# A change to a kernel

A Trainium2 kernel in Tile for eight cores. Each change is traced through the code before it is run; then its result is given, and at the end why.

## The inputs

From the reference program:

~~~python
D_MODEL = 1024
BATCH = 1
SEQ = 256
DEPTH = 1
MOBA_HEADS = 8
MOBA_HEAD_DIM = 64
MOBA_WIDTH = MOBA_HEADS * MOBA_HEAD_DIM
MOBA_BLOCK = 256
MOBA_TOPK = 3
MOBA_QCHUNK = 16
HGRN_HEADS = 4
HGRN_EXPAND = 128
HGRN_HEAD_DIM = 128
HGRN_WIDTH = HGRN_HEADS * HGRN_EXPAND
HGRN_CHUNK = 64
IN_SIZES = (MOBA_WIDTH, MOBA_WIDTH, MOBA_WIDTH,
            HGRN_WIDTH, HGRN_WIDTH, HGRN_WIDTH, HGRN_WIDTH,
            D_MODEL, D_MODEL)
IN_COLS = sum(IN_SIZES)
PEER_HEADS = 8
PEER_NKEYS = 128
PEER_EXPERTS = PEER_NKEYS * PEER_NKEYS
PEER_KEY_DIM = 128
PEER_HALF = PEER_KEY_DIM // 2
PEER_TOPK = 16
PEER_TOKEN_CHUNK = 512
DEEPNORM_ALPHA = (2.0 * DEPTH) ** 0.25
DEEPNORM_BETA = (8.0 * DEPTH) ** -0.25
LN_EPS = 1e-5
RMS_EPS = 1e-6
kernel_name = "hybrid_moba_hgrn2_peer_deepnorm_adaln"
F32 = jnp.float32
_drawn_inputs = setup_float32
def setup_float32(seed: int = 0) -> dict:
    key = jax.random.key(0)
    ks = jax.random.split(key, 20)
    D, L = D_MODEL, DEPTH
    n = jax.random.normal
    return {
        'x': n(ks[0], (BATCH, SEQ, D), F32),
        'c': n(ks[1], (BATCH, D), F32),
        'w_ada': n(ks[2], (L, D, 6 * D), F32) * (0.5 * D ** -0.5),
        'b_ada': n(ks[3], (L, 6 * D), F32) * 0.01,
        'w_in': n(ks[4], (L, D, IN_COLS), F32) * D ** -0.5,
        'w_branch_a': n(ks[5], (L, MOBA_WIDTH, D), F32) * (MOBA_WIDTH ** -0.5 * DEEPNORM_BETA),
        'w_branch_b': n(ks[6], (L, HGRN_WIDTH, D), F32) * (HGRN_WIDTH ** -0.5 * DEEPNORM_BETA),
        'w_out': n(ks[7], (L, D, D), F32) * (D ** -0.5 * DEEPNORM_BETA),
        'hgrn_lb': 1.0 + 0.1 * n(ks[8], (L + 1, HGRN_WIDTH), F32),
        'hgrn_norm_g': 1.0 + 0.01 * n(ks[9], (L, HGRN_WIDTH), F32),
        'ln1_g': 1.0 + 0.01 * n(ks[10], (L, D), F32),
        'ln1_b': 0.01 * n(ks[11], (L, D), F32),
        'peer_wq': n(ks[12], (L, D, PEER_HEADS * PEER_KEY_DIM), F32) * D ** -0.5,
        'peer_subkeys': n(ks[13], (L, PEER_HEADS, 2, PEER_NKEYS, PEER_HALF), F32) * PEER_HALF ** -0.5,
        'peer_u': n(ks[14], (L, PEER_EXPERTS, D), F32) * D ** -0.5,
        'peer_v': n(ks[15], (L, PEER_EXPERTS, D), F32) * DEEPNORM_BETA,
        'ln2_g': 1.0 + 0.01 * n(ks[16], (L, D), F32),
        'ln2_b': 0.01 * n(ks[17], (L, D), F32),
    }
def setup_float32(seed=0):
    import zlib
    import numpy as np
    out = dict(_drawn_inputs(seed))
    spreads = {}
    factors = {'b_ada': 5.304,
     'hgrn_lb': 23.841,
     'hgrn_norm_g': 200.0,
     'ln1_g': 66.909,
     'ln1_b': 66.349,
     'ln2_g': 194.414,
     'ln2_b': 188.271,
     'w_branch_a': 2.78}
    for name, (base, spread) in spreads.items():
        noise = np.random.default_rng([zlib.crc32(name.encode()), seed]).standard_normal(out[name].shape)
        drawn = base * np.exp(spread * noise) if base else spread * noise
        out[name] = __import__('jax').numpy.asarray(drawn.astype(out[name].dtype))
    for name, factor in factors.items():
        out[name] = (out[name] * factor).astype(out[name].dtype)
    return out
def setup_inputs():
    return {k: jnp.asarray(v).astype(jnp.bfloat16) for k, v in setup_float32(0).items()}
~~~

## The kernel

This version passes the check below. Parts that the changes do not touch are left out, as marked.

~~~python
import numpy as np
import ml_dtypes
import concourse.bass as bass
import concourse.tile as tile
from concourse import mybir
from concourse.kernels.custom_comms.mesh import (
    tile_mesh_allgather_device,
    tile_mesh_alltoall_device,
    tile_mesh_reducescatter_device,
)
ACT = mybir.ActivationFunctionType
OP = mybir.AluOpType
AX = mybir.AxisListType
BF = mybir.dt.bfloat16
F32 = mybir.dt.float32
U32 = mybir.dt.uint32
G = [list(range(8))]
ALPHA = 2.0 ** 0.25
NOSYNC = mybir.DependencyInfo(mybir.DependencyClass.NoSync, mybir.DependencyReason.DATA)
SYNC = mybir.DependencyInfo(mybir.DependencyClass.Sync, mybir.DependencyReason.DATA)
ALL = ("core_a", "core_b", "hbm")
SEGLEN = [16, 8, 5, 4, 3, 2, 2, 2] + [1] * 8
ENG = {mybir.EngineType.PE, mybir.EngineType.SP, mybir.EngineType.Activation, mybir.EngineType.DVE, mybir.EngineType.Pool}
GR = ((0, 16), (16, 8), (24, 8))
START = [int(v) for v in np.concatenate([[0], np.cumsum(SEGLEN)[:-1]])]
NC_ = sum(SEGLEN)
def input_shard_spec():
    return {
        "c": (None, ALL),
        "w_ada": (None, ALL, None),
        "w_branch_a": (None, None, ALL),
        "w_branch_b": (None, None, ALL),
        "w_out": (None, None, ALL),
        "hgrn_lb": (None, ("core_a", "core_b")),
        "hgrn_norm_g": (None, ALL),
        "peer_u": (None, ALL, None),
        "peer_v": (None, ALL, None),
    }
def _consts():
    c = np.zeros((128, 3, 128), np.float32)
    c[:, 0] = np.eye(128)
    c[:, 1] = np.arange(128)[None, :]
    s = np.arange(128)[:, None]
    t = np.arange(128)[None, :]
    c[:, 2] = ((s // 64) == (t // 64)) & (s <= t)
    d = np.zeros((128, 3, 16), np.float32)
    d[:, 0] = np.asarray(START)[None]
    d[:, 1] = np.asarray([0] + SEGLEN[:-1])[None]
    d[:, 2] = np.arange(16)[None]
    bias = np.zeros((8, 128, 384), np.float32)
    q = np.arange(128)[:, None]
    for h in range(8):
        sl = 2.0 ** -(h + 1)
# ... lines 54 to 60 left out
def kernel(tc, ins, outs):
    nc = tc.nc
    V, S, P, T = nc.vector, nc.scalar, nc.gpsimd, nc.tensor
    cst_np, bias_np, sel_np = _consts()
    sel_d = nc.inline_tensor(sel_np, name="sel_np")
    cst_d = nc.inline_tensor(cst_np, name="cst_np")
    bias_d = nc.inline_tensor(bias_np, name="bias_np")
    with tc.sbuf_pool(name="sb", bufs=1) as sb, \
            tc.sbuf_pool(name="us", bufs=6) as us, \
            tc.sbuf_pool(name="wk", bufs=2) as wk, \
            tc.psum_pool(name="pt", bufs=2) as pt, \
            tc.psum_pool(name="pm", bufs=2) as pm, \
            tc.psum_pool(name="pa", bufs=4) as pa, \
            tc.manual_schedule(engines=ENG):
        def st(name, shape, dt=F32, tag=None):
            return sb.tile(shape, dt, name=name, tag=tag or name)
        def tr():
            return pt.tile([128, 1024], BF, name="trp", tag="tr")
        def mm():
            return pm.tile([128, 512], F32, name="mmp", tag="mm")
        def acc():
            return pa.tile([128, 512], F32, name="accp", tag="acc")
        cT = st("cT", [128, 1], BF)
        nc.sync.dma_start(out=cT[:], in_=ins["c"][0:1, :].rearrange("a p -> p a"))
        wada = st("wada", [128, 6144], BF, "big12")
        S.dma_start(out=wada[:, 0:2048], in_=ins["w_ada"][0, :, 0:2048])
        xn = st("xn", [128, 2, 1024], BF)
        nc.sync.dma_start(out=xn[:], in_=ins["x"][0].rearrange("(a p) d -> p a d", p=128))
        cst = st("cst", [128, 432], BF)
        S.dma_start(out=cst[:], in_=cst_d[:, :])
        S.preload_act_table_set("natural_log_exp_and_others")
        pid = nc.sync.partition_id()
        ident = cst[:, 0:128]
        iota = cst[:, 128:256]
        hmask = cst[:, 256:384]
        k3c = cst[:, 384:432].rearrange("p (n a) -> p n a", n=3)
        ones = st("ones", [128, 128], BF)
        V.memset(ones[:], 1.0)
        prm = [st("prm%d" % i, [n, 128], BF) for i, n in enumerate((64, 32))]
        for t in prm:
            V.memset(t[:], 0.0)
# ... lines 102 to 107 left out
        rst = st("rst", [128, 256])
        V.memset(rst[:], 1.0)
        V.memset(rst[:].rearrange("p (n t) -> p n t", n=4)[:, :, 0:1], 0.0)
        bulk = []
        def dep(later, earlier):
            tc.add_manual_dep(later.ins, earlier.ins.name, SYNC, reason="load order")
        def bload(out, in_, depth=5):
            i = nc.sync.dma_start(out=out, in_=in_)
            if len(bulk) >= depth:
                dep(i, bulk[-depth])
            bulk.append(i)
            return i
        win = st("win", [128, 8, 960], BF, "big15")
        wsrc = ins["w_in"][0]
        def wload(col, off, n):
            bload(win[:, :, col:col + n], wsrc[:, bass.ds(off, n)].rearrange("(k p) n -> p k n", p=128))
# ... lines 124 to 127 left out
        def hload(kh, col, off, depth=4):
            bload(win[:, 4 * kh:4 * kh + 4, col:col + 128],
                  wsrc[512 * kh:512 * kh + 512, bass.ds(off, 128)].rearrange("(k p) n -> p k n", p=128), depth)
# ... lines 131 to 143 left out
        bias = st("bias", [128, 384], BF)
        bload(bias[:], bias_d[bass.ds(p128, 128), :])
        for i, nm in enumerate(("ln1_g", "ln1_b", "ln2_g", "ln2_b")):
# ... lines 147 to 149 left out
        wab = st("wab", [128, 8, 128], BF)
# ... lines 151 to 156 left out
        sel = st("sel", [128, 8])
        bload(sel[:], sel_d[bass.ds(p128, 128), :])
        wout = st("wout", [128, 8, 128], BF)
        bload(wout[:], ins["w_out"][0].rearrange("(k p) n -> p k n", p=128), 3)
        usrc = ins["peer_u"][0].rearrange("(l p) d -> p l d", p=128)
        uns = []
        def uload(l):
            un = us.tile([128, 1024], BF, name="un")
            bload(un[:], usrc[:, l, :], 3)
            uns.append(un)
        for l in range(8):
            uload(l)
        sk = st("sk", [128, 8, 128], BF)
        bload(sk[:], ins["peer_subkeys"][0].rearrange("h p n d -> n h p d"), 3)
        wq = st("wq", [128, 8, 1024], BF, "big16")
        wqsrc = ins["peer_wq"][0].rearrange("(k p) n -> p k n", p=128)
        for k in range(8):
            bload(wq[:, k, :], wqsrc[:, k, :], 3)
        for l in range(8, 16):
            uload(l)
        bload(wada[:, 5120:6144], ins["w_ada"][0, :, 5120:6144], 3)
        vt = st("vt", [128, 16, 1024], BF)
        vsrc = ins["peer_v"][0].rearrange("(l p) d -> p l d", p=128)
        for l in range(16):
            bload(vt[:, l, :], vsrc[:, l, :], 3)
        def sig(dst, ps):
            S.activation(dst, ps, ACT.Exp, scale=-1.0)
            S.activation(dst, dst, ACT.Ln, bias=1.0)
            S.activation(dst, dst, ACT.Exp, scale=-1.0)
        def warm(n):
            ps = mm()
            for _ in range(n):
                T.matmul(ps[:, 0:128], ones[:], ones[:], start=True, stop=True)
# ... lines 190 to 196 left out
        adaT = st("adaT", [128, 48])
        def ada_part(j0, j1, nm):
            n = j1 - j0
            ps = mm()
            for j in range(j0, j1):
                T.matmul(ps[:, 2 * (j - j0):2 * (j - j0) + 2], wada[:, 128 * j:128 * j + 128], chl[:], start=True, stop=True)
            part = st("adap" + nm, [128, n])
            V.tensor_reduce(part[:], ps[:, 0:2 * n].rearrange("p (j a) -> p j a", a=2), AX.X, OP.add)
            got = st("adag" + nm, [128, 8, n])
            tile_mesh_allgather_device(tc, got[:], part[:], "R p f -> S p R f", replica_groups=G, stream="ada" + nm)
            return got
        def ada_sum(got, j0, j1):
            V.tensor_reduce(adaT[:, j0:j1], got[:].rearrange("p s j -> p j s"), AX.X, OP.add)
        warm(20)
        got = ada_part(0, 16, "a")
        k3 = st("k3", [128, 3, 16, 16], BF)
        P.tensor_copy(k3[:], k3c.unsqueeze(3).to_broadcast([128, 3, 16, 16]))
        iotaE = st("iotaE", [128, 128, 8], BF)
        P.tensor_copy(iotaE[:], iota.unsqueeze(2).to_broadcast([128, 128, 8]))
        hT = st("hT", [128, 8, 256], BF)
        KS = ((0, 1, 2, 3), (4, 5, 6), (7,))
        tx = [tr(), tr(), None]
        warm(6)
        tx[2] = pm.tile([128, 256], BF, name="mmx", tag="mm")
# ... lines 221 to 225 left out
        ptv = pa.tile([128, 1024], BF, name="ptv", tag="acc")
# ... lines 227 to 239 left out
        lb = st("lb", [128, 3])
        V.tensor_tensor(lb[:, 0:1], prmT[:, 48:49], prmT[:, 49:50], OP.subtract)
        sig(lb[:, 0:1], lb[:, 0:1])
        V.tensor_scalar(lb[:, 1:2], lb[:, 0:1], -1.0, 1.0, OP.mult, OP.add)
        V.tensor_scalar(lb[:, 2:3], lb[:, 0:1], 1.0, None, OP.subtract)
        uth = [st("ut%d" % i, [128, 8, 8, 128], BF) for i in range(2)]
        def utr(l):
            t_ = tr()
            for k in range(8):
                T.transpose(t_[:, 128 * k:128 * k + 128], uns[l][:, 128 * k:128 * k + 128], ident)
            return t_
        def uev(l, t_, eng):
            dst = uth[l // 8][:, l % 8, :, :].rearrange("p k e -> p (k e)")
            if eng is V:
                V.tensor_copy(dst, t_[:])
            else:
                S.activation(dst, t_[:], ACT.Copy)
        KORD = (0, 4, 1, 5, 2, 3, 6, 7)
        def projT(ps, col, m):
            for k in KORD:
                T.matmul(ps, win[:, k, col:col + m], hT[:, k, :], start=(k == 0), stop=(k == 7))
        p_f = acc()
        projT(p_f[:, 0:256], 576, 128)
# ... lines 263 to 266 left out
        lf = st("lf", [128, 256])
        S.activation(lf[:], f[:], ACT.Ln, bias=lb[:, 0:1], scale=lb[:, 1:2])
        kk = st("kk", [128, 256])
# ... lines 270 to 272 left out
        qs_ = st("qs_", [128, 256])
        sig(qs_[:], p_q[:, 0:256])
        b3 = b[:].rearrange("p (n t) -> p n t", n=4)
        dl = st("dl", [128, 4, 64])
        V.tensor_tensor(dl[:], b3[:, :, 63:64].to_broadcast([128, 4, 64]), b3, OP.subtract)
        dr = st("dr", [128, 4, 64])
        V.tensor_tensor(dr[:], b3, b3[:, :, 32:33].to_broadcast([128, 4, 64]), OP.subtract)
        drf = dr[:].rearrange("p n t -> p (n t)")
        e1 = st("e1", [128, 256])
        e2 = st("e2", [128, 256])
        e3 = st("e3", [128, 256])
        e4 = st("e4", [128, 256])
        qd = st("qd", [128, 256], BF)
# ... lines 286 to 343 left out
        am = wk.tile([128, 2, 128], BF, name="am")
# ... lines 345 to 358 left out
        sga = st("sga", [128, 256])
        sgb = st("sgb", [128, 256])
# ... lines 361 to 391 left out
        yall = st("yall", [128, 8, 256], BF)
# ... lines 393 to 412 left out
        mix = st("mix", [128, 256], BF)
        V.tensor_tensor(mix[:], sga[:], sgb[:], OP.add)
        mall = st("mall", [128, 8, 256], BF, "xn")
        tile_mesh_allgather_device(tc, mall[:], mix[:], "R p f -> S p R f", replica_groups=G)
        ada_sum(got, 16, 40)
        V.tensor_tensor(adaT[:, 16:40], adaT[:, 16:40], prmT[:, 16:40], OP.add)
        gt1 = st("gt1", [128, 9])
        V.tensor_tensor(gt1[:, 0:8], adaT[:, 16:24], sel[:], OP.mult)
        V.tensor_reduce(gt1[:, 8:9], gt1[:, 0:8], AX.X, OP.add)
        LN1G, LN1B, LN2G, LN2B = (prmT[:, 52 + 8 * i:60 + 8 * i] for i in range(4))
        gm = st("gm", [128, 8])
        bm = st("bm", [128, 8])
        V.tensor_scalar(adaT[:, 32:40], adaT[:, 32:40], 1.0, None, OP.add)
        V.tensor_tensor(gm[:], LN1G, adaT[:, 32:40], OP.mult)
        V.tensor_tensor(bm[:], LN1B, adaT[:, 32:40], OP.mult)
        V.tensor_tensor(bm[:], bm[:], adaT[:, 24:32], OP.add)
        for l in range(4):
            uev(l, utr(l), (S, V)[l % 2])
        p_out = acc()
        for k in range(8):
            T.matmul(p_out[:, 0:256], wout[:, k, :], mall[:, k, :], start=(k == 0), stop=(k == 7))
        osend = st("osend", [128, 8, 32], F32, "e1")
        V.scalar_tensor_tensor(osend[:].rearrange("p r t -> p (r t)"), p_out[:, 0:256], gt1[:, 8:9], xoT[:], OP.mult, OP.add)
        orecv = st("orecv", [128, 8, 32], F32, "e2")
        tile_mesh_alltoall_device(tc, orecv[:], osend[:], replica_groups=G)
        for l in range(4, 7):
            uev(l, utr(l), (S, V)[l % 2])
        def bc(ap8, n=32):
            return ap8.unsqueeze(2).to_broadcast([128, 8, n])
        def ln_stats(r, nm, n):
            sq = st("sq" + nm, [128, 8, n], F32, {"1": "e4"}.get(nm))
            S.activation(sq[:], r, ACT.Square)
            red = st("red" + nm, [128, 2, n])
            V.tensor_reduce(red[:, 0], r.rearrange("p k t -> p t k"), AX.X, OP.add)
            V.tensor_reduce(red[:, 1], sq[:].rearrange("p k t -> p t k"), AX.X, OP.add)
            return red
        def ln_apply(r, red, nm, n, gain):
# ... lines 450 to 453 left out
            S.activation(var[:], ps[:, 0:n], ACT.Square)
            V.tensor_tensor(var[:], ps[:, n:2 * n], var[:], OP.subtract)
            S.activation(var[:], var[:], ACT.Ln, bias=eps_l[:])
            S.activation(var[:], var[:], ACT.Exp, scale=-0.5)
            z = st("z" + nm, [128, 8, n], F32, {"1": "dr"}.get(nm))
            V.tensor_tensor(z[:], r, mu, OP.subtract)
            zg = st("zg" + nm, [128, 8, n], F32, {"1": "dl"}.get(nm))
            V.tensor_tensor(zg[:], z[:], bc(gain, n), OP.mult)
            rb = var[:].unsqueeze(1).to_broadcast([128, 8, n])
            V.tensor_tensor(zg[:], zg[:], rb, OP.mult)
            return z, zg, rb
        r2 = orecv
        red1 = ln_stats(r2[:], "1", 32)
        z1, h2, rb1 = ln_apply(r2[:], red1, "1", 32, gm[:])
        h2hi = st("h2hi", [128, 8, 32], BF)
        V.tensor_tensor(h2hi[:], h2[:], bc(bm[:]), OP.add)
        h2a = st("h2a", [128, 8, 256], BF, "hT")
        tile_mesh_allgather_device(tc, h2a[:], h2hi[:].rearrange("p k t -> p (k t)"), "R p f -> S p R f", replica_groups=G)
        x1 = st("x1", [128, 8, 32], F32, "b")
        P.tensor_tensor(x1[:], z1[:], rb1, OP.mult)
        P.tensor_tensor(x1[:], x1[:], bc(LN1G), OP.mult)
        P.tensor_tensor(x1[:], x1[:], bc(LN1B), OP.add)
        skT = st("skT", [128, 8, 128], BF)
        t_ = tr()
        for h in range(8):
            T.transpose(t_[:, 128 * h:128 * h + 128], sk[:, h, :], ident)
        S.activation(skT[:].rearrange("p h n -> p (h n)"), t_[:], ACT.Copy)
        uev(7, utr(7), S)
        warm(8)
        p_q2 = acc()
        for k in range(8):
            for h in range(8):
# ... lines 486 to 492 left out
        s12 = st("s12", [128, 2, 2, 128])
        for p in range(2):
            ps = mm()
            for h in range(8):
                for a in range(2):
                    T.matmul(ps[32 * (h % 4):32 * (h % 4) + 32, 128 * (h // 4):128 * (h // 4) + 128],
                             qhl[64 * p:64 * p + 64, a, h, :], skT[64 * p:64 * p + 64, h, :],
                             start=(a == 0), stop=(a == 1), tile_position=(64 * p, 32 * (h % 4)))
            S.activation(s12[:, p].rearrange("p g n -> p (g n)"), ps[:, 0:256], ACT.Copy)
        ga_ = st("gelu", [128, 2, 16, 8, 16], BF, "big15")
        def mm1(l2):
            ps = acc()
            for l in range(2):
                for k in range(8):
                    T.matmul(ps[:, 256 * l:256 * l + 256].rearrange("p (s t) -> p s t", s=8), uth[l2 // 4][:, (2 * l2 + l) % 8, k, :],
                             h2a[:].rearrange("p s (k t) -> p s k t", k=8)[:, :, k, :], start=(k == 0), stop=(k == 7))
            return ps
        def gelu(l2, ps):
            for l in range(2):
                S.activation(ga_[:, :, 2 * l2 + l].rearrange("p h s t -> p s h t"),
                             ps[:, 256 * l:256 * l + 256].rearrange("p (s h t) -> p s h t", s=8, h=2), ACT.Gelu)
        m1 = [None] * 8
        uev(8, utr(8), S)
        m1[0] = mm1(0)
        for l in (9, 10):
            uev(l, utr(l), S)
        m1[1] = mm1(1)
        v16 = st("v16", [128, 2, 2, 16])
        i16 = st("i16", [128, 2, 2, 16], U32)
        def top16(val, idx, src, n):
            V.max(val[:, 0:8], src)
            V.max_index(idx[:, 0:8], val[:, 0:8], src)
            tmp = wk.tile([128, n], F32, name="mr%d" % n)
            V.match_replace(tmp[:], val[:, 0:8], src, -3e38)
            V.max(val[:, 8:16], tmp[:])
            V.max_index(idx[:, 8:16], val[:, 8:16], tmp[:])
        for p in range(2):
            for g in range(2):
                top16(v16[:, p, g], i16[:, p, g], s12[:, p, g], 128)
        if16 = st("if16", [128, 2, 2, 16])
        V.tensor_copy(if16[:], i16[:])
        dif = st("dif", [128, 2, 16])
        V.tensor_copy(dif[:, :, 0:1], if16[:, 0, :, 0:1])
        V.tensor_tensor(dif[:, :, 1:16], if16[:, 0, :, 1:16], if16[:, 0, :, 0:15], OP.subtract)
        difE = st("difE", [128, 2, 16, 16], BF, "sga")
        i2E = st("i2E", [128, 2, 16, 16], BF, "sgb")
        S.activation(i2E[:], if16[:, 1].unsqueeze(3).to_broadcast([128, 2, 16, 16]), ACT.Copy)
        S.activation(difE[:], dif[:].unsqueeze(3).to_broadcast([128, 2, 16, 16]), ACT.Copy)
        for l in (11, 12):
            uev(l, utr(l), S)
        m1[2] = mm1(2)
        ut13 = utr(13)
        ut14 = utr(14)
        m1[3] = mm1(3)
        cand = st("cand", [128, 2, NC_])
        for a0, cnt, ln in ((0, 1, 16), (1, 1, 8), (2, 1, 5), (3, 1, 4), (4, 1, 3), (5, 3, 2), (8, 8, 1)):
            o = cand[:, :, START[a0]:START[a0] + cnt * ln].rearrange("p g (a b) -> p g a b", b=ln)
            V.tensor_tensor(o, v16[:, 0, :, a0:a0 + cnt].unsqueeze(3).to_broadcast([128, 2, cnt, ln]),
                            v16[:, 1, :, 0:ln].unsqueeze(2).to_broadcast([128, 2, cnt, ln]), OP.add)
        best = st("best", [128, 2, 16])
        pos = st("pos", [128, 2, 16], U32)
        for g in range(2):
            top16(best[:, g], pos[:, g], cand[:, g], NC_)
        posb = st("posb", [128, 2, 16], BF)
        V.tensor_copy(posb[:], pos[:])
        ge = st("ge", [128, 2, 16])
        zs = st("zs", [128, 2])
        V.tensor_tensor(ge[:], best[:], best[:, :, 0:1].to_broadcast([128, 2, 16]), OP.subtract)
        S.activation(ge[:], ge[:], ACT.Exp)
        S.preload_act_table_set("gelu_and_others")
        posf = st("posf", [128, 2, 16])
        V.tensor_copy(posf[:], pos[:])
        jrow = st("jrow", [128, 3, 2, 16])
        msk = st("msk", [128, 2, 16, 16], BF, "lf")
        prd = st("prd", [128, 2, 16, 16], BF, "kk")
        prd2 = st("prd2", [128, 2, 16, 16], BF, "f")
        bst = st("bst", [128, 2, 16])
        bsb = st("bsb", [128, 2, 16], BF)
        sh = [128, 2, 16, 16]
        def kb(ap):
            return ap.unsqueeze(2).to_broadcast(sh)
        def tb(i):
            return k3[:, i].unsqueeze(1).to_broadcast(sh)
        def asum(out, p):
            V.tensor_reduce(out, p[:].rearrange("p g a k -> p g k a"), AX.X, OP.add)
        V.tensor_tensor(msk[:], kb(posb[:]), tb(0), OP.is_ge)
        V.tensor_tensor(prd[:], msk[:], tb(1), OP.mult)
        V.tensor_tensor(prd2[:], msk[:], difE[:], OP.mult)
        asum(bst[:], prd)
        V.tensor_tensor(bsb[:], posf[:], bst[:], OP.subtract)
        asum(jrow[:, 0], prd2)
        V.tensor_tensor(prd[:], kb(bsb[:]), tb(2), OP.is_equal)
        V.tensor_reduce(zs[:], ge[:], AX.X, OP.add)
        V.tensor_tensor(prd[:], prd[:], i2E[:], OP.mult)
        V.reciprocal(zs[:], zs[:])
        asum(jrow[:, 1], prd)
        V.tensor_tensor(jrow[:, 2], ge[:], zs[:].unsqueeze(2).to_broadcast([128, 2, 16]), OP.mult)
        jT = st("jT", [128, 3, 32])
        V.transpose(jT[:].rearrange("p n t -> p (n t)"), jrow[:].rearrange("p n g k -> p (n g k)"))
        jb = st("jb", [128, 3, 32], BF)
        V.tensor_copy(jb[:], jT[:])
        gelu(0, m1[0])
        uev(13, ut13, S)
        gelu(1, m1[1])
        uev(14, ut14, S)
        ut15 = utr(15)
        m1[4] = mm1(4)
        got = ada_part(40, 48, "c")
        gelu(2, m1[2])
        uev(15, ut15, S)
        gelu(3, m1[3])
        m1[5] = mm1(5)
        gelu(4, m1[4])
        gelu(5, m1[5])
        grecv = []
        for gi_, (g0, gn) in enumerate(GR):
            gsend = st("gsend%d" % gi_, [128, 8, 16, gn], BF, ("big12", "gs1", "gs2")[gi_])
            for q in range(gn // 8):
                t0 = g0 + 8 * q
                o1 = wk.tile([128, 128, 8], BF, name="o1")
                o2 = wk.tile([128, 128, 8], BF, name="o2")
                def jr(n):
                    return jb[:, n, t0:t0 + 8].unsqueeze(1).to_broadcast([128, 128, 8])
                V.tensor_tensor(o1[:], iotaE[:], jr(0), OP.is_equal)
                V.tensor_tensor(o2[:], iotaE[:], jr(1), OP.is_equal)
                V.tensor_tensor(o2[:], o2[:], jr(2), OP.mult)
                for q4 in range(2):
                    ps = mm()
                    for t in range(4):
                        T.matmul(ps[:, 128 * t:128 * t + 128], o2[:, :, 4 * q4 + t], o1[:, :, 4 * q4 + t], start=True, stop=True)
                    c0 = 8 * q + 4 * q4
                    S.activation(gsend[:, :, :, c0:c0 + 4].rearrange("p r l t -> p t (r l)"),
                                 ps[:].rearrange("p (t i) -> p t i", t=4), ACT.Copy)
            gr = st("grecv%d" % gi_, [128, 8, 16 * gn], BF, ("yall", "xn", "gr2")[gi_])
            tile_mesh_alltoall_device(tc, gr[:], gsend[:].rearrange("p r l t -> p r (l t)"), replica_groups=G)
            grecv.append(gr)
            if gi_ < 2:
                m1[6 + gi_] = mm1(6 + gi_)
                gelu(6 + gi_, m1[6 + gi_])
        S.preload_act_table_set("natural_log_exp_and_others")
        ada_sum(got, 40, 48)
        V.tensor_tensor(adaT[:, 40:48], adaT[:, 40:48], prmT[:, 40:48], OP.add)
        wt = []
        for gi_, (g0, gn) in enumerate(GR):
# ... lines 637 to 645 left out
        def m2(g, l0, l1):
            n8 = 8 * GR[g.i][1]
            for l in range(l0, l1):
                for j in range(8):
                    T.matmul(g.ys[j // 4][:, n8 * (j % 4):n8 * (j % 4) + n8], vt[:, l, 128 * j:128 * j + 128],
                             wt[g.i][:, l].rearrange("p s t -> p (s t)"), start=(l == 0 and j % 4 == 0), stop=(l == 15 and j % 4 == 3))
        def exchange(g):
            gn = GR[g.i][1]
            ysend = st("ysend%d" % g.i, [128, 8, 8, gn], BF, ("xo", "wab", "wout")[g.i])
            for j4 in range(2):
                dst = ysend[:, :, 4 * j4:4 * j4 + 4, :].rearrange("p r j t -> p j r t")
                src = g.ys[j4][:, 0:32 * gn].rearrange("p (j r t) -> p j r t", j=4, r=8)
                if j4:
                    V.tensor_copy(dst, src)
                else:
                    S.activation(dst, src, ACT.Copy)
            g.yr = st("yr%d" % g.i, [128, 8, 8 * gn], BF, ("skT", "gs1", "gs2")[g.i])
            tile_mesh_alltoall_device(tc, g.yr[:], ysend[:].rearrange("p r j t -> p r (j t)"), replica_groups=G, stream="y")
        def resid(g):
            g0, gn = GR[g.i]
            ps = mm()
            for s in range(8):
                T.matmul(ps[:, 0:8 * gn], ident, g.yr[:, s, :], start=(s == 0), stop=(s == 7))
            yf = st("yf%d" % g.i, [128, 8, gn])
            g.r3 = st("r3%d" % g.i, [128, 8, gn])
            V.tensor_tensor(yf[:], ps[:, 0:8 * gn].rearrange("p (j t) -> p j t", j=8), bc(adaT[:, 40:48], gn), OP.mult)
            V.scalar_tensor_tensor(g.r3[:], x1[:, :, g0:g0 + gn], ALPHA, yf[:], OP.mult, OP.add)
            g.red = ln_stats(g.r3[:], "2%d" % g.i, gn)
        def norm(g):
            g0, gn = GR[g.i]
            _, z2, _ = ln_apply(g.r3[:], g.red, "2%d" % g.i, gn, LN2G)
            g.zo = st("zo%d" % g.i, [128, 8, gn], BF)
            V.tensor_tensor(g.zo[:], z2[:], bc(LN2B, gn), OP.add)
        def store(g):
            g0, gn = GR[g.i]
            zt = (tr(), tr())
            for k in range(8):
                T.transpose(zt[k // 4][0:gn, 128 * (k % 4):128 * (k % 4) + 128], g.zo[:, k, :], ident)
            on = st("on%d" % g.i, [gn, 1024], BF, ("sk", "osq", "bias")[g.i])
            V.tensor_copy(on[:, 0:512], zt[0][0:gn, 0:512])
            S.activation(on[:, 512:1024], zt[1][0:gn, 0:512], ACT.Copy)
            og = st("og%d" % g.i, [gn, 8, 1024], BF, ("big16", "ut0", "ut1")[g.i])
            tile_mesh_allgather_device(tc, og[:], on[:], "R p f -> S p R f", replica_groups=G, stream="o")
            nc.sync.dma_start(out=outs[0][0].rearrange("(r t) d -> t r d", t=32)[g0:g0 + gn], in_=og[:])
# ... lines 690 to 719 left out
~~~

## The check

Each version is built for the chip and then run in the instruction-level simulator with its race detector on. The run must end, and the outputs must be finite and agree with the reference within bounds. A version can fail by a data race, a semaphore race, a deadlock, NaN or inf, wrong values, a read of memory that it has not written, or a refusal by the build. The simulator fills memory that was never written with NaN and refuses most reads of bytes that still belong to an earlier tile. Tile gives a tile its slot at its first write; tiles of one tag take their slots in the order in which the code first writes them, while other ready work may be reordered; a deadlock over slots is found when the kernel is built.

## Change 1, to the kernel above

~~~diff
--- before.py
+++ after.py
@@ -19,11 +19,11 @@
 NOSYNC = mybir.DependencyInfo(mybir.DependencyClass.NoSync, mybir.DependencyReason.DATA)
 SYNC = mybir.DependencyInfo(mybir.DependencyClass.Sync, mybir.DependencyReason.DATA)
 ALL = ("core_a", "core_b", "hbm")
-SEGLEN = [16, 8, 5, 4, 3, 2, 2, 2] + [1] * 8
+SEGS = ((0, 1, 16), (1, 1, 8), (2, 2, 5), (4, 4, 3), (8, 8, 1))
 ENG = {mybir.EngineType.PE, mybir.EngineType.SP, mybir.EngineType.Activation, mybir.EngineType.DVE, mybir.EngineType.Pool}
 GR = ((0, 16), (16, 8), (24, 8))
-START = [int(v) for v in np.concatenate([[0], np.cumsum(SEGLEN)[:-1]])]
-NC_ = sum(SEGLEN)
+START = [int(v) for v in np.cumsum([0] + [c * n for _, c, n in SEGS])]
+NC_ = START[-1]
 def input_shard_spec():
     return {
         "c": (None, ALL),
@@ -43,10 +43,8 @@
     s = np.arange(128)[:, None]
     t = np.arange(128)[None, :]
     c[:, 2] = ((s // 64) == (t // 64)) & (s <= t)
-    d = np.zeros((128, 3, 16), np.float32)
-    d[:, 0] = np.asarray(START)[None]
-    d[:, 1] = np.asarray([0] + SEGLEN[:-1])[None]
-    d[:, 2] = np.arange(16)[None]
+    d = np.zeros((128, 8, 8), np.float32)
+    d[:] = (np.arange(128)[:, None] // 16 == np.arange(8)[None])[:, :, None]
     bias = np.zeros((8, 128, 384), np.float32)
     q = np.arange(128)[:, None]
     for h in range(8):
@@ -66,7 +64,7 @@
     cst_d = nc.inline_tensor(cst_np, name="cst_np")
     bias_d = nc.inline_tensor(bias_np, name="bias_np")
     with tc.sbuf_pool(name="sb", bufs=1) as sb, \
-            tc.sbuf_pool(name="us", bufs=6) as us, \
+            tc.sbuf_pool(name="us", bufs=5) as us, \
             tc.sbuf_pool(name="wk", bufs=2) as wk, \
             tc.psum_pool(name="pt", bufs=2) as pt, \
             tc.psum_pool(name="pm", bufs=2) as pm, \
@@ -86,14 +84,14 @@
         S.dma_start(out=wada[:, 0:2048], in_=ins["w_ada"][0, :, 0:2048])
         xn = st("xn", [128, 2, 1024], BF)
         nc.sync.dma_start(out=xn[:], in_=ins["x"][0].rearrange("(a p) d -> p a d", p=128))
-        cst = st("cst", [128, 432], BF)
+        cst = st("cst", [128, 448], BF)
         S.dma_start(out=cst[:], in_=cst_d[:, :])
         S.preload_act_table_set("natural_log_exp_and_others")
         pid = nc.sync.partition_id()
         ident = cst[:, 0:128]
         iota = cst[:, 128:256]
         hmask = cst[:, 256:384]
-        k3c = cst[:, 384:432].rearrange("p (n a) -> p n a", n=3)
+        hbm = cst[:, 384:448].rearrange("p (h t) -> p h t", h=8)
         ones = st("ones", [128, 128], BF)
         V.memset(ones[:], 1.0)
         prm = [st("prm%d" % i, [n, 128], BF) for i, n in enumerate((64, 32))]
@@ -158,11 +156,13 @@
         bload(sel[:], sel_d[bass.ds(p128, 128), :])
         wout = st("wout", [128, 8, 128], BF)
         bload(wout[:], ins["w_out"][0].rearrange("(k p) n -> p k n", p=128), 3)
-        usrc = ins["peer_u"][0].rearrange("(l p) d -> p l d", p=128)
+        usrc = ins["peer_u"][0].rearrange("(l e b) (q d) -> l q (e b) d", b=4, e=32, q=4)
         uns = []
         def uload(l):
-            un = us.tile([128, 1024], BF, name="un")
-            bload(un[:], usrc[:, l, :], 3)
+            un = us.tile([128, 4, 256], BF, name="un")
+            i = nc.sync.dma_start(out=un[:].rearrange("(q e) b d -> q (e b) d", q=4), in_=usrc[l])
+            dep(i, bulk[-3])
+            bulk.append(i)
             uns.append(un)
         for l in range(8):
             uload(l)
@@ -209,8 +209,6 @@
             V.tensor_reduce(adaT[:, j0:j1], got[:].rearrange("p s j -> p j s"), AX.X, OP.add)
         warm(20)
         got = ada_part(0, 16, "a")
-        k3 = st("k3", [128, 3, 16, 16], BF)
-        P.tensor_copy(k3[:], k3c.unsqueeze(3).to_broadcast([128, 3, 16, 16]))
         iotaE = st("iotaE", [128, 128, 8], BF)
         P.tensor_copy(iotaE[:], iota.unsqueeze(2).to_broadcast([128, 128, 8]))
         hT = st("hT", [128, 8, 256], BF)
@@ -242,18 +240,10 @@
         sig(lb[:, 0:1], lb[:, 0:1])
         V.tensor_scalar(lb[:, 1:2], lb[:, 0:1], -1.0, 1.0, OP.mult, OP.add)
         V.tensor_scalar(lb[:, 2:3], lb[:, 0:1], 1.0, None, OP.subtract)
-        uth = [st("ut%d" % i, [128, 8, 8, 128], BF) for i in range(2)]
+        uth = [st("ut%d" % i, [128, 8, 4, 256], BF) for i in range(2)]
         def utr(l):
-            t_ = tr()
-            for k in range(8):
-                T.transpose(t_[:, 128 * k:128 * k + 128], uns[l][:, 128 * k:128 * k + 128], ident)
-            return t_
-        def uev(l, t_, eng):
-            dst = uth[l // 8][:, l % 8, :, :].rearrange("p k e -> p (k e)")
-            if eng is V:
-                V.tensor_copy(dst, t_[:])
-            else:
-                S.activation(dst, t_[:], ACT.Copy)
+            V.transpose(uth[l // 8][:, l % 8].bitcast(F32).rearrange("p c (e b) -> p b c e", b=4),
+                        uns[l][:].bitcast(F32).rearrange("p b (c d) -> p b c d", c=4))
         KORD = (0, 4, 1, 5, 2, 3, 6, 7)
         def projT(ps, col, m):
             for k in KORD:
@@ -414,6 +404,8 @@
         V.tensor_tensor(mix[:], sga[:], sgb[:], OP.add)
         mall = st("mall", [128, 8, 256], BF, "xn")
         tile_mesh_allgather_device(tc, mall[:], mix[:], "R p f -> S p R f", replica_groups=G)
+        for l in range(4):
+            utr(l)
         ada_sum(got, 16, 40)
         V.tensor_tensor(adaT[:, 16:40], adaT[:, 16:40], prmT[:, 16:40], OP.add)
         gt1 = st("gt1", [128, 9])
@@ -426,8 +418,6 @@
         V.tensor_tensor(gm[:], LN1G, adaT[:, 32:40], OP.mult)
         V.tensor_tensor(bm[:], LN1B, adaT[:, 32:40], OP.mult)
         V.tensor_tensor(bm[:], bm[:], adaT[:, 24:32], OP.add)
-        for l in range(4):
-            uev(l, utr(l), (S, V)[l % 2])
         p_out = acc()
         for k in range(8):
             T.matmul(p_out[:, 0:256], wout[:, k, :], mall[:, k, :], start=(k == 0), stop=(k == 7))
@@ -435,12 +425,13 @@
         V.scalar_tensor_tensor(osend[:].rearrange("p r t -> p (r t)"), p_out[:, 0:256], gt1[:, 8:9], xoT[:], OP.mult, OP.add)
         orecv = st("orecv", [128, 8, 32], F32, "e2")
         tile_mesh_alltoall_device(tc, orecv[:], osend[:], replica_groups=G)
-        for l in range(4, 7):
-            uev(l, utr(l), (S, V)[l % 2])
+        for l in range(4, 8):
+            utr(l)
         def bc(ap8, n=32):
             return ap8.unsqueeze(2).to_broadcast([128, 8, n])
+        LT = ({"1": "e4", "20": "f", "21": "sga"}, {"1": "dr", "20": "kk", "21": "sgb"}, {"1": "dl", "20": "lf", "21": "dl"})
         def ln_stats(r, nm, n):
-            sq = st("sq" + nm, [128, 8, n], F32, {"1": "e4"}.get(nm))
+            sq = st("sq" + nm, [128, 8, n], F32, LT[0].get(nm))
             S.activation(sq[:], r, ACT.Square)
             red = st("red" + nm, [128, 2, n])
             V.tensor_reduce(red[:, 0], r.rearrange("p k t -> p t k"), AX.X, OP.add)
@@ -455,9 +446,9 @@
             V.tensor_tensor(var[:], ps[:, n:2 * n], var[:], OP.subtract)
             S.activation(var[:], var[:], ACT.Ln, bias=eps_l[:])
             S.activation(var[:], var[:], ACT.Exp, scale=-0.5)
-            z = st("z" + nm, [128, 8, n], F32, {"1": "dr"}.get(nm))
+            z = st("z" + nm, [128, 8, n], F32, LT[1].get(nm))
             V.tensor_tensor(z[:], r, mu, OP.subtract)
-            zg = st("zg" + nm, [128, 8, n], F32, {"1": "dl"}.get(nm))
+            zg = st("zg" + nm, [128, 8, n], F32, LT[2].get(nm))
             V.tensor_tensor(zg[:], z[:], bc(gain, n), OP.mult)
             rb = var[:].unsqueeze(1).to_broadcast([128, 8, n])
             V.tensor_tensor(zg[:], zg[:], rb, OP.mult)
@@ -468,18 +459,27 @@
         h2hi = st("h2hi", [128, 8, 32], BF)
         V.tensor_tensor(h2hi[:], h2[:], bc(bm[:]), OP.add)
         h2a = st("h2a", [128, 8, 256], BF, "hT")
-        tile_mesh_allgather_device(tc, h2a[:], h2hi[:].rearrange("p k t -> p (k t)"), "R p f -> S p R f", replica_groups=G)
+        ps = mm()
+        psv = ps[:, 0:256].rearrange("p (v u a t) -> p v u a t", v=2, u=2, a=2)
+        for u in range(2):
+            for a in range(2):
+                for q in range(4):
+                    T.matmul(psv[32 * q:32 * q + 32, :, u, a, :], ident[:, bass.ds(64 * u + a, 32, step=2)],
+                             h2hi[:, 2 * q:2 * q + 2, :], start=True, stop=True, tile_position=(0, 32 * q))
+        h2p = st("h2p", [128, 256], BF)
+        S.activation(h2p[:], ps[:, 0:256], ACT.Copy)
+        tile_mesh_allgather_device(tc, h2a[:], h2p[:], "R p f -> S p R f", replica_groups=G)
         x1 = st("x1", [128, 8, 32], F32, "b")
         P.tensor_tensor(x1[:], z1[:], rb1, OP.mult)
         P.tensor_tensor(x1[:], x1[:], bc(LN1G), OP.mult)
         P.tensor_tensor(x1[:], x1[:], bc(LN1B), OP.add)
+        Mt = st("Mt", [128, 16, 2, 16], BF)
+        P.memset(Mt[:], 0.0)
         skT = st("skT", [128, 8, 128], BF)
         t_ = tr()
         for h in range(8):
             T.transpose(t_[:, 128 * h:128 * h + 128], sk[:, h, :], ident)
         S.activation(skT[:].rearrange("p h n -> p (h n)"), t_[:], ACT.Copy)
-        uev(7, utr(7), S)
-        warm(8)
         p_q2 = acc()
         for k in range(8):
             for h in range(8):
@@ -499,12 +499,13 @@
                              qhl[64 * p:64 * p + 64, a, h, :], skT[64 * p:64 * p + 64, h, :],
                              start=(a == 0), stop=(a == 1), tile_position=(64 * p, 32 * (h % 4)))
             S.activation(s12[:, p].rearrange("p g n -> p (g n)"), ps[:, 0:256], ACT.Copy)
+        MMX = {0: 5, 8: 6, 24: 7}
         ga_ = st("gelu", [128, 2, 16, 8, 16], BF, "big15")
         def mm1(l2):
             ps = acc()
             for l in range(2):
                 for k in range(8):
-                    T.matmul(ps[:, 256 * l:256 * l + 256].rearrange("p (s t) -> p s t", s=8), uth[l2 // 4][:, (2 * l2 + l) % 8, k, :],
+                    T.matmul(ps[:, 256 * l:256 * l + 256].rearrange("p (s t) -> p s t", s=8), uth[l2 // 4][:, (2 * l2 + l) % 8, k // 2, bass.ds(k % 2, 128, step=2)],
                              h2a[:].rearrange("p s (k t) -> p s k t", k=8)[:, :, k, :], start=(k == 0), stop=(k == 7))
             return ps
         def gelu(l2, ps):
@@ -512,123 +513,111 @@
                 S.activation(ga_[:, :, 2 * l2 + l].rearrange("p h s t -> p s h t"),
                              ps[:, 256 * l:256 * l + 256].rearrange("p (s h t) -> p s h t", s=8, h=2), ACT.Gelu)
         m1 = [None] * 8
-        uev(8, utr(8), S)
-        m1[0] = mm1(0)
-        for l in (9, 10):
-            uev(l, utr(l), S)
-        m1[1] = mm1(1)
         v16 = st("v16", [128, 2, 2, 16])
         i16 = st("i16", [128, 2, 2, 16], U32)
+        def chains(*c):
+            for ops in zip(*c):
+                for f_ in ops:
+                    f_()
         def top16(val, idx, src, n):
-            V.max(val[:, 0:8], src)
-            V.max_index(idx[:, 0:8], val[:, 0:8], src)
             tmp = wk.tile([128, n], F32, name="mr%d" % n)
-            V.match_replace(tmp[:], val[:, 0:8], src, -3e38)
-            V.max(val[:, 8:16], tmp[:])
-            V.max_index(idx[:, 8:16], val[:, 8:16], tmp[:])
+            return [lambda: V.max(val[:, 0:8], src),
+                    lambda: V.match_replace(tmp[:], val[:, 0:8], src, -3e38),
+                    lambda: V.max_index(idx[:, 0:8], val[:, 0:8], src),
+                    lambda: V.max(val[:, 8:16], tmp[:]),
+                    lambda: V.max_index(idx[:, 8:16], val[:, 8:16], tmp[:])]
         for p in range(2):
-            for g in range(2):
-                top16(v16[:, p, g], i16[:, p, g], s12[:, p, g], 128)
+            chains(*[top16(v16[:, p, g], i16[:, p, g], s12[:, p, g], 128) for g in range(2)])
+        m1[0] = mm1(0)
+        m1[1] = mm1(1)
+        m1[2] = mm1(2)
+        m1[3] = mm1(3)
+        cand = st("cand", [128, 2, NC_])
+        best = st("best", [128, 2, 16])
+        cd2 = st("cd2", [128, 2, NC_])
+        cd3 = st("cd3", [128, 2, NC_])
+        for i, (a0, cnt, ln) in enumerate(SEGS):
+            o = cand[:, :, START[i]:START[i + 1]].rearrange("p g (a b) -> p g a b", b=ln)
+            V.tensor_tensor(o, v16[:, 0, :, a0:a0 + cnt].unsqueeze(3).to_broadcast([128, 2, cnt, ln]),
+                            v16[:, 1, :, 0:ln].unsqueeze(2).to_broadcast([128, 2, cnt, ln]), OP.add)
         if16 = st("if16", [128, 2, 2, 16])
         V.tensor_copy(if16[:], i16[:])
-        dif = st("dif", [128, 2, 16])
-        V.tensor_copy(dif[:, :, 0:1], if16[:, 0, :, 0:1])
-        V.tensor_tensor(dif[:, :, 1:16], if16[:, 0, :, 1:16], if16[:, 0, :, 0:15], OP.subtract)
-        difE = st("difE", [128, 2, 16, 16], BF, "sga")
-        i2E = st("i2E", [128, 2, 16, 16], BF, "sgb")
-        S.activation(i2E[:], if16[:, 1].unsqueeze(3).to_broadcast([128, 2, 16, 16]), ACT.Copy)
-        S.activation(difE[:], dif[:].unsqueeze(3).to_broadcast([128, 2, 16, 16]), ACT.Copy)
-        for l in (11, 12):
-            uev(l, utr(l), S)
-        m1[2] = mm1(2)
-        ut13 = utr(13)
-        ut14 = utr(14)
-        m1[3] = mm1(3)
-        cand = st("cand", [128, 2, NC_])
-        for a0, cnt, ln in ((0, 1, 16), (1, 1, 8), (2, 1, 5), (3, 1, 4), (4, 1, 3), (5, 3, 2), (8, 8, 1)):
-            o = cand[:, :, START[a0]:START[a0] + cnt * ln].rearrange("p g (a b) -> p g a b", b=ln)
-            V.tensor_tensor(o, v16[:, 0, :, a0:a0 + cnt].unsqueeze(3).to_broadcast([128, 2, cnt, ln]),
-                            v16[:, 1, :, 0:ln].unsqueeze(2).to_broadcast([128, 2, cnt, ln]), OP.add)
-        best = st("best", [128, 2, 16])
-        pos = st("pos", [128, 2, 16], U32)
+        def sel16(g):
+            return [lambda: V.max(best[:, g, 0:8], cand[:, g]),
+                    lambda: V.match_replace(cd2[:, g], best[:, g, 0:8], cand[:, g], -3e38),
+                    lambda: V.max(best[:, g, 8:16], cd2[:, g]),
+                    lambda: V.match_replace(cd3[:, g], best[:, g, 8:16], cd2[:, g], -3e38)]
+        chains(sel16(0), sel16(1))
+        iT = st("iT", [128, 2, 32])
+        V.transpose(iT[:].rearrange("p n t -> p (n t)"), if16[:].rearrange("p n g k -> p (n g k)"))
+        nb = st("nb", [128, 2])
+        zs = st("zs", [128, 2])
+        V.tensor_scalar(nb[:], best[:, :, 0], -1.0, None, OP.mult)
+        ib = st("ib", [128, 2, 32], BF)
+        V.tensor_copy(ib[:], iT[:])
+        ge = st("ge", [128, 2, NC_])
+        eb = st("eb", [128, 2, 16])
         for g in range(2):
-            top16(best[:, g], pos[:, g], cand[:, g], NC_)
-        posb = st("posb", [128, 2, 16], BF)
-        V.tensor_copy(posb[:], pos[:])
-        ge = st("ge", [128, 2, 16])
-        zs = st("zs", [128, 2])
-        V.tensor_tensor(ge[:], best[:], best[:, :, 0:1].to_broadcast([128, 2, 16]), OP.subtract)
-        S.activation(ge[:], ge[:], ACT.Exp)
+            S.activation(eb[:, g], best[:, g], ACT.Exp, bias=nb[:, g:g + 1], accum_out=zs[:, g:g + 1])
+        for g in range(2):
+            S.activation(ge[:, g], cand[:, g], ACT.Exp, bias=nb[:, g:g + 1])
         S.preload_act_table_set("gelu_and_others")
-        posf = st("posf", [128, 2, 16])
-        V.tensor_copy(posf[:], pos[:])
-        jrow = st("jrow", [128, 3, 2, 16])
-        msk = st("msk", [128, 2, 16, 16], BF, "lf")
-        prd = st("prd", [128, 2, 16, 16], BF, "kk")
-        prd2 = st("prd2", [128, 2, 16, 16], BF, "f")
-        bst = st("bst", [128, 2, 16])
-        bsb = st("bsb", [128, 2, 16], BF)
-        sh = [128, 2, 16, 16]
-        def kb(ap):
-            return ap.unsqueeze(2).to_broadcast(sh)
-        def tb(i):
-            return k3[:, i].unsqueeze(1).to_broadcast(sh)
-        def asum(out, p):
-            V.tensor_reduce(out, p[:].rearrange("p g a k -> p g k a"), AX.X, OP.add)
-        V.tensor_tensor(msk[:], kb(posb[:]), tb(0), OP.is_ge)
-        V.tensor_tensor(prd[:], msk[:], tb(1), OP.mult)
-        V.tensor_tensor(prd2[:], msk[:], difE[:], OP.mult)
-        asum(bst[:], prd)
-        V.tensor_tensor(bsb[:], posf[:], bst[:], OP.subtract)
-        asum(jrow[:, 0], prd2)
-        V.tensor_tensor(prd[:], kb(bsb[:]), tb(2), OP.is_equal)
-        V.tensor_reduce(zs[:], ge[:], AX.X, OP.add)
-        V.tensor_tensor(prd[:], prd[:], i2E[:], OP.mult)
+        for l in (8, 9):
+            utr(l)
         V.reciprocal(zs[:], zs[:])
-        asum(jrow[:, 1], prd)
-        V.tensor_tensor(jrow[:, 2], ge[:], zs[:].unsqueeze(2).to_broadcast([128, 2, 16]), OP.mult)
-        jT = st("jT", [128, 3, 32])
-        V.transpose(jT[:].rearrange("p n t -> p (n t)"), jrow[:].rearrange("p n g k -> p (n g k)"))
-        jb = st("jb", [128, 3, 32], BF)
-        V.tensor_copy(jb[:], jT[:])
-        gelu(0, m1[0])
-        uev(13, ut13, S)
-        gelu(1, m1[1])
-        uev(14, ut14, S)
-        ut15 = utr(15)
+        V.scalar_tensor_tensor(ge[:], cd3[:], -2e38, ge[:], OP.is_lt, OP.mult)
+        for i, (a0, cnt, ln) in enumerate(SEGS):
+            def rg(t):
+                return t[:, :, START[i]:START[i + 1]].rearrange("p g (a b) -> p g a b", b=ln)
+            V.tensor_tensor(Mt[:, 0:ln, :, a0:a0 + cnt].rearrange("p b g a -> p g a b"), rg(ge),
+                            zs[:].unsqueeze(2).unsqueeze(3).to_broadcast([128, 2, cnt, ln]), OP.mult)
+        MT = st("MT", [128, 16, 32], BF)
+        V.transpose(MT[:].rearrange("p b t -> p (b t)"), Mt[:].rearrange("p b g a -> p (b g a)"))
+        for l in (10, 11):
+            utr(l)
+        for i in range(4):
+            gelu(i, m1[i])
         m1[4] = mm1(4)
         got = ada_part(40, 48, "c")
-        gelu(2, m1[2])
-        uev(15, ut15, S)
-        gelu(3, m1[3])
-        m1[5] = mm1(5)
         gelu(4, m1[4])
-        gelu(5, m1[5])
         grecv = []
+        UT = {0: (12, 13), 1: (14, 15)}
         for gi_, (g0, gn) in enumerate(GR):
             gsend = st("gsend%d" % gi_, [128, 8, 16, gn], BF, ("big12", "gs1", "gs2")[gi_])
             for q in range(gn // 8):
                 t0 = g0 + 8 * q
                 o1 = wk.tile([128, 128, 8], BF, name="o1")
                 o2 = wk.tile([128, 128, 8], BF, name="o2")
+                o3 = wk.tile([128, 8, 16, 8], BF, name="o3")
                 def jr(n):
-                    return jb[:, n, t0:t0 + 8].unsqueeze(1).to_broadcast([128, 128, 8])
+                    return ib[:, n, t0:t0 + 8].unsqueeze(1).to_broadcast([128, 128, 8])
                 V.tensor_tensor(o1[:], iotaE[:], jr(0), OP.is_equal)
+                V.tensor_tensor(o3[:], MT[:, :, t0:t0 + 8].unsqueeze(1).to_broadcast([128, 8, 16, 8]),
+                                hbm.unsqueeze(2).to_broadcast([128, 8, 16, 8]), OP.mult)
                 V.tensor_tensor(o2[:], iotaE[:], jr(1), OP.is_equal)
-                V.tensor_tensor(o2[:], o2[:], jr(2), OP.mult)
+                for l in UT.get(t0 // 8, ()):
+                    utr(l)
+                o3f = o3[:].rearrange("p h b t -> p (h b) t")
+                xs = [None, None]
+                for q4 in range(2):
+                    px = pt.tile([128, 512], F32, name="trx", tag="tr")
+                    for t in range(4):
+                        T.matmul(px[:, 128 * t:128 * t + 128], o3f[:, :, 4 * q4 + t], o1[:, :, 4 * q4 + t], start=True, stop=True)
+                    xs[q4] = wk.tile([128, 512], BF, name="xs")
+                    S.activation(xs[q4][:], px[:], ACT.Copy)
+                if t0 in MMX:
+                    m1[MMX[t0]] = mm1(MMX[t0])
+                    gelu(MMX[t0], m1[MMX[t0]])
                 for q4 in range(2):
                     ps = mm()
                     for t in range(4):
-                        T.matmul(ps[:, 128 * t:128 * t + 128], o2[:, :, 4 * q4 + t], o1[:, :, 4 * q4 + t], start=True, stop=True)
+                        T.matmul(ps[:, 128 * t:128 * t + 128], o2[:, :, 4 * q4 + t], xs[q4][:, 128 * t:128 * t + 128], start=True, stop=True)
                     c0 = 8 * q + 4 * q4
                     S.activation(gsend[:, :, :, c0:c0 + 4].rearrange("p r l t -> p t (r l)"),
                                  ps[:].rearrange("p (t i) -> p t i", t=4), ACT.Copy)
             gr = st("grecv%d" % gi_, [128, 8, 16 * gn], BF, ("yall", "xn", "gr2")[gi_])
             tile_mesh_alltoall_device(tc, gr[:], gsend[:].rearrange("p r l t -> p r (l t)"), replica_groups=G)
             grecv.append(gr)
-            if gi_ < 2:
-                m1[6 + gi_] = mm1(6 + gi_)
-                gelu(6 + gi_, m1[6 + gi_])
         S.preload_act_table_set("natural_log_exp_and_others")
         ada_sum(got, 40, 48)
         V.tensor_tensor(adaT[:, 40:48], adaT[:, 40:48], prmT[:, 40:48], OP.add)
@@ -651,7 +640,7 @@
                              wt[g.i][:, l].rearrange("p s t -> p (s t)"), start=(l == 0 and j % 4 == 0), stop=(l == 15 and j % 4 == 3))
         def exchange(g):
             gn = GR[g.i][1]
-            ysend = st("ysend%d" % g.i, [128, 8, 8, gn], BF, ("xo", "wab", "wout")[g.i])
+            ysend = st("ysend%d" % g.i, [128, 8, 8, gn], BF, ("yall", "wab", "wout")[g.i])
             for j4 in range(2):
                 dst = ysend[:, :, 4 * j4:4 * j4 + 4, :].rearrange("p r j t -> p j r t")
                 src = g.ys[j4][:, 0:32 * gn].rearrange("p (j r t) -> p j r t", j=4, r=8)
@@ -666,8 +655,8 @@
             ps = mm()
             for s in range(8):
                 T.matmul(ps[:, 0:8 * gn], ident, g.yr[:, s, :], start=(s == 0), stop=(s == 7))
-            yf = st("yf%d" % g.i, [128, 8, gn])
-            g.r3 = st("r3%d" % g.i, [128, 8, gn])
+            yf = st("yf%d" % g.i, [128, 8, gn], F32, ("e3", "dr", None)[g.i])
+            g.r3 = st("r3%d" % g.i, [128, 8, gn], F32, ("qs_", "e1", None)[g.i])
             V.tensor_tensor(yf[:], ps[:, 0:8 * gn].rearrange("p (j t) -> p j t", j=8), bc(adaT[:, 40:48], gn), OP.mult)
             V.scalar_tensor_tensor(g.r3[:], x1[:, :, g0:g0 + gn], ALPHA, yf[:], OP.mult, OP.add)
             g.red = ln_stats(g.r3[:], "2%d" % g.i, gn)
~~~

### Trace

1. The hunks in order.
   - Constants: `SEGLEN` becomes `SEGS`, with new `START` and `NC_`; the constant `d` becomes a 128x8x8 mask, and `cst` is 448 columns wide.
   - `us` drops to 5 slots; `un` becomes `[128, 4, 256]` with a new load pattern.
   - `k3` goes. `uth` becomes `[128, 8, 4, 256]`, and `utr` is one VectorE transpose. PSUM evacuation and `uev` go.
   - `utr(0..3)` and `utr(4..7)` move; LN temporaries take tags through `LT`.
   - `h2hi` is permuted by 16 matmuls into `h2p`, then gathered. `Mt` is zeroed on GpSimd. `warm(8)` goes.
   - `mm1` reads weights with step 2. Top-16 chains interleave; position decoding becomes `cd2`, `cd3`, `ge`, `Mt`, `MT`, `iT`, `ib`.
   - The scatter becomes two matmuls through `o3`, `px` (tag "tr") and `xs`. `MMX` and `UT` place the remaining work.
   - `ysend0` moves to tag "yall"; `yf` and `r3` take tags.

2. Segment numbers: 16 + 8 + 10 + 12 + 8 = 54, so `START` is 0, 16, 24, 34, 46, 54. The old total was 50; row 3 gains one candidate, rows 5 to 7 one each. The new set contains the old one, so the top 16 cannot be lost. `cst` holds 3·128 + 64 = 448 columns, matching the tile. The assembly inside `_consts` is left out and not guessed at.

3. Weight layout. The load means partition 32q+e, slot b, column d to hold U[128l+4e+b, 256q+d]. Viewed as fp32, `un` is `[p, b, c=4, d=32]`. A 32x32 transpose per (b, c) puts the value at partition 32q+d, block c, fp32 column 4e+b. In bf16 this is column 2·expert+a, feature 256q+64c+2d+a. `mm1` takes `k // 2` as c and `ds(k % 2, 128, step=2)`: for k=0, columns 0 to 254; for k=7, c=3 and columns 1 to 255. Both are in range, with experts in order. Whole fp32 words move, so no bf16 half is split.

4. Does `h2p` use the same feature order? For (q, v, u, a), `ident[:, bass.ds(64 * u + a, 32, step=2)]` selects partition 64u+a+2d of `h2hi[:, 2q+v]`. The feature is 128(2q+v)+64u+a+2d = 256q+64(2v+u)+2d+a. The PSUM column group is 4v+2u+a, equal to 2c+a. With q=v=u=a=0 it starts at 0; with all at maximum the last is 768+128+64+1+62 = 1023. Each matmul is one `start=True, stop=True` product on quadrant q. Clearing the bits keeps the data already written, as the Trainium skill's PSUM page states.

5. Does the new load address SBUF as intended? `un[:].rearrange("(q e) b d -> q (e b) d", q=4)` has row pitch 1024, so flat it is steps 32768, 256, 1 with counts 4, 128, 256. The middle step runs 128·256 elements, across 32 partitions. The Trainium skill's DMA page warns that an SBUF-side pattern whose non-leading dim steps whole partitions builds and runs but is mis-addressed on the chip, the data landing further along the same partition. A destination walked through a DGE shape register is exempt; the printed line does not show which lowering occurs. If the check takes the chip's reading, partitions 0, 32, 64 and 96 alone receive data and the next transpose reads unwritten bytes. If it takes the flat reading, each of the 128·4·256 elements is written once, where step 3 needs it. The SBUF page itself describes such patterns as flat `partition * row + element` indexing. This remains the main open risk.

6. Slots of "un": loads 0 to 4 are free; load 5 waits for `utr(0)`, load 8 for `utr(3)`, load 13 for `utr(8)`, load 15 for `utr(10)`. `utr(0)` stands on VectorE after `mix`; the weights for `mix` and `wout` are issued earlier on SP. `utr(8)` needs routing, hence `sk` and `wq`, issued before load 8. `ada_part(40, 48, "c")` needs the wada load behind load 15; `utr(10)` precedes its reduction on VectorE. No cycle appears in the order of these queues.

7. Routing. `best` receives two lots of eight; `cd3` has all sixteen replaced by -3e38. `OP.is_lt` against -2e38 gives 1 exactly there, times `ge`. The exponent is at most 0 because `nb` is minus the maximum. `zs` sums the same sixteen exponentials by `accum_out`. Partial writes into `Mt` leave unused (b, a) pairs at the GpSimd zeros, written first. The five segments have `Mt` shapes such as [2, 1, 16] and, last, [2, 8, 1], matching `rg(ge)`.

8. Scatter. `MT` puts (g, a) on partition 32q+16g+a, and `hbm` is one where p // 16 equals h. `px[(h b), i]` therefore selects weight M[a, b] at first index i; top-16 indices are distinct per head, so there is one term and bf16 `xs` adds no second rounding. `o2` has rank b on the same partition 16h+b. The second product gives [j, i], the old orientation.

9. Scheduling of that loop. t0=0: `utr(12, 13)`, `mm1(5)` reading l=10, 11, done before. t0=8: `utr(14, 15)`, `mm1(6)` reading 12, 13. t0=16: neither. t0=24: `mm1(7)` reading 14, 15. Products 0 to 3 fill the four `acc` slots and `gelu` frees them before `mm1(4)`. `px` is 512 fp32, one 2 KiB bank like "tr". Two `xs` slots serve two live tiles; the next write follows the matmuls that read them.

10. Tags. "dr" and "dl" hold `z1` and `h2`, both read before group 1 finishes; "e1" holds `osend`, consumed by the exchange before `r31`. "yall" holds `grecv0` until the left-out `wt` lines; `ysend0` is written after the product that needs `wt[0]`. `ln_apply` is partly left out but its shape is unchanged.

11. Space: `o3` and `xs` add 6144 bytes and small tiles about 4.3 KiB; `us`, `k3`, the removed decode tiles and LN reuse return roughly 9.4 KiB. The total cannot be formed from the printed lines.

12. Weighing: layouts, masks, tags and queue order agree by count. The riskiest new access is the partition-crossing `un` destination; under flat indexing it covers the tile exactly, as in step 5. The same access under chip addressing would fail first as a read of unwritten memory. The forecast is a pass, held with moderate confidence because of that one access.

Verdict before the run: it passes the check (chance of passing: 60 in 100).

### Result

The version read memory that it had not written, or went out of bounds.

~~~text
concourse.bass_interp.WorkerFailure: Worker process crashed during simulation: 1 (exit code 1), 2 (exit code 1), 3 (exit code 1), 4 (exit code 1), 5 (exit code 1), 6 (exit code 1), 7 (exit code 1), 8 (exit code 1)
Worker 1 raised ValueError: un_173: access pattern [[32768, 4], [256, 128], [1, 256]] at element offset 0, with 2-byte elements, spans bytes [0, 65536) of each partition, counted from the tensor's first byte there, but the tensor's bytes there are [0, 2048). On trn2 a run past the end does not wrap into the next partition: it lands on whatever is allocated after the tensor in the same one. Keep the access inside the tensor, or allocate one tensor that covers the whole range
(The other workers' errors are in this exception's `raised`, and on stderr.)
~~~

## Trying a fix

Step 5 of the trace found this fault. The rearrange "(q e) b d -> q (e b) d" on `un` gives the message's [[32768, 4], [256, 128], [1, 256]], whose 128 steps of 256 stay in one partition: 65536 bytes against 2048. Each q needs its own DMA over 32 partitions.

~~~diff
--- before.py
+++ after.py
@@ -157,11 +157,10 @@
         wout = st("wout", [128, 8, 128], BF)
         bload(wout[:], ins["w_out"][0].rearrange("(k p) n -> p k n", p=128), 3)
-        usrc = ins["peer_u"][0].rearrange("(l e b) (q d) -> l q (e b) d", b=4, e=32, q=4)
+        usrc = ins["peer_u"][0].rearrange("(l e b) (q d) -> l q e b d", b=4, e=32, q=4)
         uns = []
         def uload(l):
             un = us.tile([128, 4, 256], BF, name="un")
-            i = nc.sync.dma_start(out=un[:].rearrange("(q e) b d -> q (e b) d", q=4), in_=usrc[l])
-            dep(i, bulk[-3])
-            bulk.append(i)
+            for q in range(4):
+                bload(un[32 * q:32 * q + 32, :, :], usrc[l, q], 8)
             uns.append(un)
         for l in range(8):
~~~

Each destination is now 32 partitions by 4 by 256, with partitions in dim 0 alone and 2048 bytes in each, and four of them cover the tile once. The transposes need no change. Sixty-four loads replace sixteen, so slot waits and load order are the new risk, with at most eight pieces allowed ahead. No SBUF is added. The first fault stopped the run early, so the strided transposes, the routing and the scatter are still untried. Chance of passing: 72 in 100.

The patched version passed the check.

The pass confirms that four loads of 32 partitions fill `un` as the transposes expect, and that nothing the first fault hid fails this check; it was not run on a chip. The patch cures the fault. It gives up the single DMA per tile, and the window ahead shrinks from three whole tiles to eight quarters, two tiles' worth. The value 8 was not tested against others.

## Why change 1 failed

The deciding rule is in the message and in the Trainium skill's SBUF and DMA pages: only dim 0 chooses partitions, and later dims do not move to another one (the DMA page exempts only a destination walked through a DGE shape register). Before the change the load wrote `un[:]` whole, with its 128 partitions as dim 0.

A chip would be harmed too: by the DMA page such a copy builds, runs and puts data in unrelated SBUF bytes.

The trace in hindsight. Step 5 found the place and formed the right pattern, then left it between two readings. Its sentence "The SBUF page itself describes such patterns as flat `partition * row + element` indexing" is half of what the page says and misleads as evidence for the flat reading: the page goes on to say that the chip does not follow it. The shape-register exemption was treated as open, though the printed load is a plain `nc.sync.dma_start` into a fixed tile view. Comparing the extent of the two later dims with one row of the tile would have closed it.

Step 5 also foresaw a read of unwritten bytes at the next transpose; the run stopped at the load's own access. Step 12 then ranked a found violation below a pass.

Step 11 gives its 9.4 KiB without itemising it. The patched version allocates the same tiles and passed, so they fit. Step 3's layout was not what the failing load would give on the chip; the patched version's four loads supply it, and `utr` and `mm1` stand unchanged.

To carry over. When a change regroups an SBUF tile's partition dim in a DMA view, write out the [step, count] list and check that the dims after the first, taken together with the start offset, stay within one row of the tile. If they do not, the data goes along the same partition, except where a destination is walked through a DGE shape register.
